# A change to a kernel

A Trainium2 kernel in raw Bass. Each change is traced through the code before it is run; then its result is given, and at the end why.

## The inputs

From the reference program:

~~~python
D_MODEL = 1024
BATCH = 1
SEQ = 1024
DEPTH = 1
DEC_BATCH = 8
DEC_SEQ = 8
PAST_LEN = 8192
PAGE_SIZE = 128
N_MEM = 256
MEM_HEADS = 4
MEM_DH = D_MODEL // MEM_HEADS
RET_HEADS = 4
RET_W = D_MODEL // 2
RET_DV = RET_W // RET_HEADS
RET_DK = RET_DV // 2
RET_QK = RET_HEADS * RET_DK
RET_CHUNK = 128
ROPE_BASE = 10000.0
RWKV_N = 64
RWKV_W = D_MODEL - RET_W
RWKV_HEADS = RWKV_W // RWKV_N
LORA_W = 64
LORA_A = 64
LORA_G = 128
LNX_EPS = 64e-5
N_RET_COLS = 2 * RET_QK + 2 * RET_W
N_RWKV_COLS = 3 * RWKV_W + LORA_W + LORA_A + LORA_G
N_IN_COLS = N_RET_COLS + N_RWKV_COLS
N_GROUPS = 4
EXP_PER_GROUP = 8
N_EXPERTS = N_GROUPS * EXP_PER_GROUP
TOP_K = 2
D_EXPERT = D_MODEL // 2
MOE_BLOCK = 128
EPS = 1e-6
kernel_name = 'hymba_retnet_rwkv7_hmoe_step'
~~~

The reference program's inputs, by name, type and shape:

~~~text
x_prompt: float32 [1, 1024, 1024]
x_sample: float32 [8, 8, 1024]
mem_prompt: float32 [1, 256, 1024]
state_ret: float32 [1, 8, 4, 64, 128]
state_rwkv: float32 [1, 8, 8, 64, 64]
state_shift: float32 [1, 8, 1792]
cache_mem_k: float32 [1, 8, 256, 4, 256]
cache_mem_v: float32 [1, 8, 256, 4, 256]
g_mix: float32 [1, 1024]
w_in: float32 [1, 1024, 3328]
ret_gn: float32 [1, 512]
rwkv_mu: float32 [1, 1792]
rwkv_w0: float32 [1, 512]
rwkv_w2: float32 [1, 64, 512]
rwkv_a0: float32 [1, 512]
rwkv_a2: float32 [1, 64, 512]
rwkv_g2: float32 [1, 128, 512]
rwkv_k_k: float32 [1, 512]
rwkv_k_a: float32 [1, 512]
rwkv_r_k: float32 [1, 8, 64]
rwkv_lnx_w: float32 [1, 512]
rwkv_lnx_b: float32 [1, 512]
w_out: float32 [1, 1024, 1024]
g_mem_q: float32 [1, 1024]
g_mem_kv: float32 [1, 1024]
w_mq: float32 [1, 1024, 1024]
w_mk: float32 [1, 1024, 1024]
w_mv: float32 [1, 1024, 1024]
w_mo: float32 [1, 1024, 1024]
g_ffn: float32 [1, 1024]
w_group_router: float32 [1, 1024, 4]
b_group_router: float32 [1, 4]
w_expert_router: float32 [1, 1024, 32]
b_expert_router: float32 [1, 32]
w_e_gate: float32 [1, 32, 1024, 512]
w_e_up: float32 [1, 32, 1024, 512]
w_e_down: float32 [1, 32, 512, 1024]
g_final: float32 [1024]
~~~

## The kernel

This version passes the check below. Parts that the changes do not touch are left out, as marked.

~~~python
from contextlib import ExitStack
import numpy as np
import concourse.bass as bass
from concourse import mybir
ALU = mybir.AluOpType
ACT = mybir.ActivationFunctionType
AX = mybir.AxisListType
F32 = mybir.dt.float32
I32 = mybir.dt.int32
U32 = mybir.dt.uint32
P = 128
D = 1024
KC = D // P
SEQ = 1024
DB, DS = 8, 8
NS = DB * DS
NT = SEQ // P
TILES = NT + 1
ROWS = TILES * P
PAST = 8192
NMEM, MH, MDH = 256, 4, 256
RH, RDK, RDV = 4, 64, 128
RQK, RW = RH * RDK, RH * RDV
WH, WN = 8, 64
WW = WH * WN
LW, LA, LG = 64, 64, 128
NRET = 2 * RQK + 2 * RW
NRW = 3 * WW + LW + LA + LG
NIN = NRET + NRW
NG, EPG = 4, 8
NE = NG * EPG
DE = 512
EPS = 1e-6
LNX_EPS = 64e-5
CH = 64
LEVELS = 6
CAP = P
A_MAX = 2 * (SEQ + NS)
NOVER = (A_MAX - 1) // P
NBLK = NE + NOVER
LEVELS_S = 3
# ... lines 42 to 97 left out
class Core:
# ... lines 99 to 104 left out
    def end_phase(self):
        self.nc.clear_and_free_semaphores(list(self.sems.values()))
        self.nc.all_engine_barrier()
        self.sems = {}
# ... lines 109 to 116 left out
        self.ident, self.i64 = sb("ident", [P, P]), sb("i64", [P, WN])
        self.lev = sb("lev", [P, LEVELS, CH])
        self.mset = sb("mset", [P, 2, 4, P])
        self.after = sb("after", [P, P])
# ... lines 121 to 123 left out
        rows = {"rwkv_r_k": d["rwkv_r_k"][0].rearrange("h n -> (h n)")}
# ... lines 125 to 129 left out
def phase_project(core, PS, odd_hi, odd_lo, w, mx):
    nc, d, sem = core.nc, core.dram, core.sem
    S_ = lambda n: sem("pj_" + n)
    F32R = mybir.dt.float32r
    CHUNKS = [(NRET + 448 * c, 448) for c in range(4)] + [(512 * c, 512) for c in range(3)]
    NCH = len(CHUNKS)
    shifted = lambda c: CHUNKS[c][0] >= NRET
    W, HALF, BUFS, MB = 512, KC // 2, 5, 3
# ... lines 138 to 151 left out
    with ExitStack() as ctx:
        sb = lambda n, s, t=F32: ctx.enter_context(nc.sbuf_tensor("pj_" + n, s, t))
        w_hi, w_lo = (sb("w_hi", [P, KC, W], F32R), odd_hi), (sb("w_lo", [P, KC, W], F32R), odd_lo)
        x_hi, x_lo = sb("x_hi", [P, TILES, KC, P], F32R), sb("x_lo", [P, NT, KC, P], F32R)
        xT, x = sb("xT", [P, 2, KC, P]), sb("x", [P, 2, D])
        out, pm, up = sb("out", [P, BUFS, W]), sb("pm", [P, MB, 448]), sb("up", [P, MB, 448])
        raw, tmp = sb("raw", [P, 448]), sb("tmp", [NS, W])
        mu, g, st = sb("mu", [P, NRW]), sb("g", [P, KC]), sb("st", [P, TILES, 3])
        expo = sb("expo", [P, 1])
# ... lines 161 to 164 left out
        with nc.Block() as block:
            @block.sync
            def _(sp):
# ... lines 168 to 180 left out
                def put(c, t):
                    m, (col, n) = moved(c, t), CHUNKS[c]
                    b, r = m % MB, rows_of(t)
                    cols = slice(col - NRET, col - NRET + n)
# ... lines 185 to 190 left out
                def bring(c, t):
                    m, (col, n) = moved(c, t), CHUNKS[c]
                    b, r = m % MB, rows_of(t)
                    to, cols = S_(f"up{b}"), slice(col - NRET, col - NRET + n)
# ... lines 195 to 203 left out
                def store(c, t):
                    n, (col, width) = number(c, t), CHUNKS[c]
                    if shifted(c):
                        sp.wait_ge(S_("added"), moved(c, t) + 1)
                    elif t < NT:
                        sp.wait_ge(S_("act_evicted"), act_evicted(c, t))
                    else:
                        sp.wait_ge(S_("dve_evicted"), dve_evicted(c, t))
                    sp.dma_start(d["proj"][t * P:t * P + rows_of(t), col:col + width], out[0:rows_of(t), n % BUFS, 0:width]).then_inc(S_(f"stored{n % BUFS}"), 16)
# ... lines 213 to 218 left out
                def load_rows(n):
                    t = n % TILES
                    for m in range(n - BUFS + 1, n + 1):
                        sp.wait_ge(S_(f"stored{m % BUFS}"), stores_of(m))
                    sp.dma_start(mx.pin[:, t], d["proj"][t * P:(t + 1) * P, :]).then_inc(S_("mixer_rows"), 16)
                    if t == 0:
                        sp.dma_start(mx.rope[:].rearrange("p a b c -> p (a b c)"), d["rope"][0:P, :]).then_inc(S_("mixer_rows"), 16)
# ... lines 226 to 273 left out
            def _(v):
                lk = Steps(v, S_("dve_own"))
                def w_low(c, k):
                    n = CHUNKS[c][1]
                    v.wait_ge(S_("w_high"), KC * c + k + 1)
                    src = piece(c, k // HALF)[:, k % HALF * n:(k % HALF + 1) * n]
                    v.scalar_tensor_tensor(w_lo[c % 2][:, k, 0:n], src, g[:, k:k + 1], as_f32(w_hi[c % 2][:, k, 0:n]), ALU.mult, ALU.subtract).then_inc(S_("w_split"), 1)
# ... lines 281 to 285 left out
                def shares(c, t, src, cols):
                    r, m, n = rows_of(t), moved(c, t), number(c, t)
                    rstd, width = st[0:r, t, 2:3], CHUNKS[c][1]
# ... lines 289 to 299 left out
                def evict(c, t):
                    n, (col, width) = number(c, t), CHUNKS[c]
                    cols = slice(col - NRET, col - NRET + width)
                    v.wait_ge(S_("projected"), n + 1)
                    v.wait_ge(S_("rstd"), t + 1)
                    src = PS[:, n % 8, 0:width]
# ... lines 306 to 346 left out
            def _(po):
# ... lines 348 to 351 left out
                    po.tensor_scalar(st[:, t, 1:2], st[:, t, 0:1], 1.0 / D, EPS, ALU.mult, ALU.add).then_inc(S_("ms"), 1)
                    po.wait_ge(S_("ms"), t + 1)
                    po.tensor_tensor(st[:, t, 2:3], st[:, t, 1:2], expo[:], ALU.pow).then_inc(S_("rstd"), 1)
# ... lines 355 to 362 left out
                        po.tensor_tensor(o, o, up[0:r, m % MB, 0:width], ALU.add).then_inc(S_("added"), 1)
            @block.scalar
            def _(act):
                def w_high(c, k):
# ... lines 367 to 370 left out
                    src = piece(c, k // HALF)[:, k % HALF * n:(k % HALF + 1) * n]
# ... lines 372 to 375 left out
                def square(t):
                    act.wait_ge(S_(f"x_loaded{t % 2}"), 16 * (t // 2 + 1))
                    act.activation(x[:, t % 2], x[:, t % 2], ACT.Square, accum_out=st[:, t, 0:1]).then_inc(S_("squares"), 1)
# ... lines 379 to 425 left out
            def _(pe):
# ... lines 427 to 446 left out
def phase_mixers(core, PS, mx):
# ... lines 448 to 451 left out
    PR, HP, RP = 2, WH // 2, RH // 2
# ... lines 453 to 455 left out
    with ExitStack() as ctx:
        sb = lambda n, s, t=F32: ctx.enter_context(nc.sbuf_tensor("mx_" + n, s, t))
        pin, rope, vec, wa, g2, ident, i64 = mx.pin, mx.rope, mx.vec, mx.wa, mx.g2, mx.ident, mx.i64
        lev, mset, after, chunk, dbias, cdec, seq, kdec = mx.lev, mx.mset, mx.after, mx.chunk, mx.dbias, mx.cdec, mx.seq, mx.kdec
        V_ = {n: vec[:, j, :] for j, n in enumerate(mx.names)}
        expo = sb("expo", [P, 8])
# ... lines 462 to 486 left out
        dg = pin[:, 1, 0:HP * DB * WN].rearrange("p (m b k) -> p m b k", m=HP, b=DB)
# ... lines 488 to 490 left out
        rows = [slice(0, CH), slice(CH, P)]
# ... lines 492 to 500 left out
        LAST = [LEVELS - 1, LEVELS_S - 1]
        S_ = lambda n: sem("mx_" + n)
        x_before = lambda i, l, g: 2 * (LEVELS - 1) * i + 2 * (l - 1) + g
        t_before = lambda i, l, g: 2 * LEVELS * i + 2 * l + g
        with nc.Block() as block:
            @block.sync
            def _(sp):
# ... lines 508 to 565 left out
            def _(v):
# ... lines 567 to 602 left out
                def operands(j):
                    st = stage[:, j % 2]
# ... lines 605 to 613 left out
                def ret_sum(j):
# ... lines 615 to 617 left out
                    v.tensor_scalar(str_[r, 1, :], str_[r, 0, :], 4.0 / RDV, 4.0 * EPS, ALU.mult, ALU.add).then_inc(S_("ret_sum"), 1)
# ... lines 619 to 746 left out
                ins.then_inc(S_("dg"), 1)
# ... lines 748 to 761 left out
            def _(po):
# ... lines 763 to 775 left out
                def key_pow(j):
                    po.wait_ge(S_("kk_sum"), j + 1)
                    po.tensor_tensor(stk[:, 2, :], stk[:, 1, :], expo[:], ALU.pow).then_inc(S_("kk_rn"), 1)
                def ret_pow(j):
                    po.wait_ge(S_("ret_sum"), j + 1)
                    po.tensor_tensor(str_[:, 2, :], str_[:, 1, :], expo[:, 0:RH], ALU.pow).then_inc(S_("ret_rn"), 1)
                def y_pow(i):
                    po.wait_ge(S_("y_sum"), i + 1)
                    po.tensor_tensor(sty[:, 4, :], sty[:, 3, :], expo[:], ALU.pow).then_inc(S_("y_rn"), 1)
# ... lines 785 to 803 left out
                po.memset(expo[:], -0.5).then_inc(S_("expo"), 1)
                po.wait_ge(S_("expo"), 1)
# ... lines 806 to 822 left out
            def _(act):
                def lora_act(j):
# ... lines 825 to 827 left out
                    act.activation(lora[:, 128:256], pin[:, j % 2, OH + 128:OH + 256], ACT.Tanh, scale=0.5).then_inc(S_("lora_act"), 1)
                def ret_tanh(j):
# ... lines 830 to 832 left out
                    act.activation(gr[:], pin[:, j % 2, OG:OG + RW], ACT.Tanh, scale=0.5).then_inc(S_("rg_tanh"), 1)
# ... lines 834 to 836 left out
                def key_square(j):
                    act.wait_ge(S_("kk_raw"), j + 1)
                    act.activation(t0[:], kk[:], ACT.Square).then_inc(S_("kk_squared"), 1)
                def rates(j):
                    act.wait_ge(S_("z_ready"), j + 1)
                    act.activation(sg[:], sg[:], ACT.Tanh, scale=0.5).then_inc(S_("z_tanh"), 1)
# ... lines 843 to 847 left out
                def decays(j):
# ... lines 849 to 860 left out
                    act.activation(pc[:, j % 2, :, 0:nch], PS[:, 5, 0:HP * nch].rearrange("p (m c) -> p m c", m=HP), ACT.Exp,
                                   bias=dbias[:, k, 3:4]).then_inc(S_("decays"), 1)
# ... lines 863 to 894 left out
                def y_square(i):
                    act.wait_ge(S_("y_centered"), i + 1)
                    act.activation(yq[:], y[:], ACT.Square).then_inc(S_("y_squared"), 1)
# ... lines 898 to 967 left out
            def _(pe):
# ... lines 969 to 996 left out
                def decays(j):
# ... lines 998 to 1005 left out
                    cols = chunk[:, 2:] if k else chunk[:, 0:2]
# ... lines 1007 to 1244 left out
                pe.wait_ge(S_("dg"), 1)
# ... lines 1246 to 1259 left out
def phase_attention(core, PS):
    nc, d, sem = core.nc, core.dram, core.sem
    S_ = lambda n: sem("at_" + n)
    F32R = mybir.dt.float32r
    NR = NG + NE
    SC = MDH ** -0.5
    MT = NMEM // P
    RING, PIECE = 3, 2
    NPC = KC // PIECE
    WK, WV, W_OUT, WQ, WO = range(5)
    NAMES = ("w_mk", "w_mv", "w_out", "w_mq", "w_mo")
    HB = 3
    with ExitStack() as ctx:
        sb = lambda n, s, t=F32: ctx.enter_context(nc.sbuf_tensor("at_" + n, s, t))
# ... lines 1274 to 1279 left out
        h, rows = sb("h", [P, HB, D]), sb("rows", [P, D])
        gf, wr = sb("gf", [P, D]), sb("wr", [P, KC, NR])
        br, lg, st = sb("br", [P, NR]), sb("lg", [P, NR]), sb("st", [P, 32])
        gkv, g, ident, expo = sb("gkv", [P, KC]), sb("g", [P, KC]), sb("ident", [P, P]), sb("expo", [P, 2])
# ... lines 1284 to 1301 left out
        with nc.Block() as block:
            @block.sync
            def _(sp):
                def load_piece(a, j):
                    n = piece(a, j)
                    if n >= RING:
                        sp.wait_ge(S_("split"), n - RING + 1)
                    src = d[NAMES[a]][0].rearrange("(c p) n -> p c n", p=P)[:, PIECE * j:PIECE * (j + 1), :]
                    sp.dma_start(ring[:, n % RING], src).then_inc(S_(f"raw{n % RING}"), 16)
# ... lines 1311 to 1318 left out
                def store_h1(t):
                    sp.wait_ge(S_("h1_ready"), t + 1)
                    sp.dma_start(d["h2"][t * P:(t + 1) * P, :], h[:, t % HB]).then_inc(S_(f"h_stored{t % HB}"), 16)
                def load_h1(i):
                    n = TILES + i
                    sp.wait_ge(S_(f"h_stored{n % HB}"), 16 * (n // HB))
                    sp.dma_start(h[:, n % HB], d["h2"][i * P:(i + 1) * P, :]).then_inc(S_(f"h_loaded{n % HB}"), 16)
                def store_h2(i):
                    n = TILES + i
                    sp.wait_ge(S_("h2_ready"), i + 1)
                    sp.dma_start(d["h2"][i * P:(i + 1) * P, :], h[:, n % HB]).then_inc(S_(f"h_stored{n % HB}"), 16)
# ... lines 1330 to 1337 left out
                sp.dma_start(ident[:], d["ident"]).then_inc(S_("small"), 16)
# ... lines 1339 to 1347 left out
                with nc.allow_non_contiguous_dma(reason="small"):
                    for dst, src in [(wr[:, :, 0:NG], d["w_group_router"][0].rearrange("(p c) n -> p c n", p=P)),
# ... lines 1350 to 1352 left out
                        sp.dma_start(dst, src).then_inc(S_("consts"), 16)
# ... lines 1354 to 1405 left out
            def _(po):
                po.memset(expo[:], -0.5).then_inc(S_("expo"), 1)
                po.wait_ge(S_("expo"), 1)
                po.wait_ge(S_("mem_ms"), 1)
                po.tensor_tensor(st[:, 8:10], st[:, 6:8], expo[:], ALU.pow).then_inc(S_("mem_rstd"), 1)
                def rstd_of(kind, par, count):
                    po.wait_ge(S_(kind + "_ms"), count)
                    po.tensor_tensor(rstd_c(par), ms_c(par), expo[:, 0:1], ALU.pow).then_inc(S_(kind + "_rstd"), 1)
# ... lines 1414 to 1423 left out
                for hd in range(MH):
                    dst = qz[:, 2 * hd:2 * hd + 2, :].rearrange("p c (b x) -> p c b x", x=MH * DS)[:, :, :, hd * DS:(hd + 1) * DS]
                    po.tensor_copy(dst, qT[:, 2 * hd:2 * hd + 2, 0:NS].rearrange("p c (b t) -> p c b t", t=DS)).then_inc(S_("qz"), 1)
                rstd_of("back", 1, TILES)
            @block.vector
            def _(v):
                lk = Steps(v, S_("dve"))
                def low(a, j):
# ... lines 1432 to 1435 left out
                    if a != WQ:
                        v.tensor_tensor(lo[:, ks, :], ring[:, n % RING], as_f32(hi[:, ks, :]), ALU.subtract).then_inc(S_("split"), 1)
# ... lines 1438 to 1441 left out
                    ins.then_inc(S_("split"), 1)
                def mean_square(src, scratch, sums, out):
                    lk(v.tensor_tensor_reduce(scratch, src, src, 1.0, 0.0, ALU.mult, ALU.add, sums))
                    return v.tensor_scalar(out, sums, 1.0 / D, EPS, ALU.mult, ALU.add)
# ... lines 1446 to 1469 left out
                def front(i):
# ... lines 1471 to 1476 left out
                    mean_square(h[:, n % HB], rows[:], st[:, 28:29], ms_c(0)).then_inc(S_("front_ms"), 1)
# ... lines 1478 to 1482 left out
                def h_low(i):
# ... lines 1484 to 1487 left out
                    v.tensor_tensor(to, two(h_bank(i))[:, :, 0:n], as_f32(a_hi[:, par, :, 0:n]), ALU.subtract).then_inc(S_("hT"), 1)
                def maxima(i, n, bank):
# ... lines 1490 to 1493 left out
                    src = PS[:, bank:bank + 2, :].rearrange("p a (b m) -> p (a b) m", m=NMEM)[:, 0:n, :]
                    lk(v.tensor_reduce(st[:, 12:12 + n], src, AX.X, ALU.max))
                    v.tensor_scalar(st[:, 16:16 + n], st[:, 12:12 + n], -SC, None, ALU.mult).then_inc(S_("nmax"), 1)
                def divide(i, n):
                    v.wait_ge(S_("exps"), i + 1)
                    lk(v.reciprocal(st[:, 24:24 + n], st[:, 20:20 + n]))
                    v.tensor_tensor(p[:, 0:n, :], p[:, 0:n, :], st[:, 24:24 + n].unsqueeze(2).to_broadcast([P, n, NMEM]), ALU.mult).then_inc(S_("p_ready"), 1)
# ... lines 1501 to 1515 left out
                def back_sum(i):
# ... lines 1517 to 1522 left out
                    mean_square(h[:, n % HB], hn[:], st[:, 29:30], ms_c(1)).then_inc(S_("back_ms"), 1)
# ... lines 1524 to 1532 left out
                v.tensor_scalar(st[:, 6:8], st[:, 10:12], 1.0 / D, EPS, ALU.mult, ALU.add).then_inc(S_("mem_ms"), 1)
# ... lines 1534 to 1552 left out
                v.tensor_scalar(Vm[:, 0], flat2(0), st[:, 8:9], None, ALU.mult).then_inc(S_("v_ready"), 1)
# ... lines 1554 to 1593 left out
                for gq in range(2):
                    v.wait_ge(S_("os_high"), 4 * gq + 4)
                    for hd in range(MH):
                        dst = slice(gq * NS // 2, (gq + 1) * NS // 2)
                        low = slice(NS + gq * NS // 2, NS + (gq + 1) * NS // 2)
                        v.tensor_tensor(o_hi[:, 2 * hd:2 * hd + 2, low].rearrange("p c (b t) -> p c b t", t=DS), own_head(hd, 6 * (1 - gq)),
                                        as_f32(o_hi[:, 2 * hd:2 * hd + 2, dst]).rearrange("p c (b t) -> p c b t", t=DS), ALU.subtract).then_inc(S_("os_low"), 1)
# ... lines 1601 to 1605 left out
            def _(act):
                def high(a, j):
                    n = piece(a, j)
                    hi = home[a % 2][0]
                    act.wait_ge(S_(f"raw{n % RING}"), 16 * (n // RING + 1))
# ... lines 1611 to 1641 left out
                def query_rows(i):
# ... lines 1643 to 1648 left out
                    if i < NT:
                        act.activation(rows[:], flat2(2), ACT.Copy, scale=rstd_c(0)).then_inc(S_("q_ready"), 1)
                    else:
                        act.wait_ge(S_("q_halves"), 1)
                        act.activation(rows[0:NS], rows[0:NS], ACT.Copy, scale=st[0:NS, 1:2]).then_inc(S_("q_ready"), 1)
                def query_turned(i):
# ... lines 1655 to 1657 left out
                    else:
                        act.wait_ge(S_("split"), NPC * 5)
# ... lines 1660 to 1662 left out
                def exps(i, n, bank):
# ... lines 1664 to 1666 left out
                    for j in range(n):
                        ins = act.activation(p[:, j, :], PS[:, bank + j // 2, j % 2 * NMEM:(j % 2 + 1) * NMEM], ACT.Exp,
                                             bias=st[:, 16 + j:17 + j], scale=SC, accum_out=st[:, 20 + j:21 + j])
# ... lines 1670 to 1692 left out
                for m in range(MT):
                    act.wait_ge(S_("wk_used"), NPC)
                    act.activation(mk[:, m], flat2(4 + 2 * m), ACT.Copy, scale=st[:, 8 + m:9 + m]).then_inc(S_("k_ready"), 1)
# ... lines 1696 to 1699 left out
                act.activation(Vm[:, 1], flat2(2), ACT.Copy, scale=st[:, 9:10]).then_inc(S_("v_ready"), 1)
# ... lines 1701 to 1719 left out
                for gq in range(2):
# ... lines 1721 to 1726 left out
                    for hd in range(MH):
                        dst = slice(gq * NS // 2, (gq + 1) * NS // 2)
                        act.copy(o_hi[:, 2 * hd:2 * hd + 2, dst].rearrange("p c (b t) -> p c b t", t=DS), own_head(hd, 6 * (1 - gq))).then_inc(S_("os_high"), 1)
# ... lines 1730 to 1745 left out
            def _(pe):
                def memory(a, j):
                    pe.wait_ge(S_("split"), piece(a, j) + 1)
# ... lines 1749 to 1761 left out
                def output(t):
# ... lines 1763 to 1767 left out
                    for j in range(NPC):
                        if t == 0:
                            pe.wait_ge(S_("split"), piece(W_OUT, j) + 1)
# ... lines 1771 to 1782 left out
                def queries(i):
                    par = (TILES + i) % 2
                    pe.wait_ge(S_("hT"), i + 1)
                    if i == 0:
                        pe.wait_ge(S_("h1_ready"), NT)
                        pe.wait_ge(S_("split"), NPC * WO)
# ... lines 1789 to 1823 left out
                def attend(i):
                    if i == 0:
                        pe.wait_ge(S_("split"), NPC * 5)
# ... lines 1827 to 1924 left out
PIECES = (("w_e_gate", 0), ("w_e_gate", 1), ("w_e_up", 0), ("w_e_up", 1), ("w_e_down", 0), ("w_e_down", 1))
PW = 2048
def expert_piece(d, j, n):
    name, half = PIECES[j]
    return d[name][0][bass.ds(n, 1)].rearrange("a (p c) m -> p (a c m)", p=P)[:, half * PW:half * PW + PW]
def phase_route(core, PS, dest, comb, slot_tok, over_info, raw):
    nc, d, sem = core.nc, core.dram, core.sem
    S_ = lambda n: sem("rt_" + n)
    NR = NG + NE
    NCNT = 2 * NE + NOVER + EPG + 8 + CAP + NBLK
    F32R = mybir.dt.float32r
    with ExitStack() as ctx:
        sb = lambda n, s, t=F32: ctx.enter_context(nc.sbuf_tensor("rt_" + n, s, t))
# ... lines 1938 to 1948 left out
        M, before = sb("M", [P, TILES, NE]), sb("before", [P, TILES + 1, NE])
# ... lines 1950 to 1958 left out
        with nc.Block() as block:
            @block.sync
            def _(sp):
                with nc.allow_non_contiguous_dma(reason="small"):
                    sp.dma_start(L[:], d["logits"].rearrange("(t p) n -> p t n", p=P)).then_inc(S_("in"), 16)
                for dst, src in ((masks[:], d["upper"]), (cnt_c[:], d["count"]), (valid[:], d["valid"]), (token[:], d["token"])):
                    sp.dma_start(dst, src).then_inc(S_("in"), 16)
                for j in range(len(PIECES)):
                    sp.dma_start(raw[:, j], expert_piece(d, j, 0)).then_inc(S_("weights"), 16)
                sp.wait_ge(S_("weights"), 96)
            @block.vector
            def _(v):
# ... lines 1971 to 2044 left out
                lk(v.tensor_copy(over_info[:], of[:]))
                v.wait_ge(S_("table"), 1)
                lk(v.tensor_copy(slot_tok[:], PS[:, 2, 0:NBLK]))
            @block.scalar
            def _(act):
# ... lines 2050 to 2054 left out
            def _(pe):
                pe.wait_ge(S_("ones"), 1)
                pe.wait_ge(S_("M_ready"), 1)
                pe.matmul(PS[:, 0, 0:TILES * NE], masks[:], M[:].rearrange("p t e -> p (t e)"), start=True, stop=False)
                pe.wait_ge(S_("before_ready"), 1)
                pe.matmul(PS[:, 0, 0:TILES * NE], ones[:], before[:, 0:TILES].rearrange("p t e -> p (t e)"), start=False, stop=True)
                pe.matmul(PS[:, 1, 0:NE], ones[:], before[:, TILES], start=True, stop=True).then_inc(S_("ranks"), 1)
                pe.wait_ge(S_("picked"), 1)
                n = 2 * TILES
# ... lines 2064 to 2070 stand in the diff
    HC = DE // P
    NP = len(PIECES)
    GU, DN = range(0, 4), range(4, 6)
    with ExitStack() as ctx:
        sb = lambda n, s, t=F32: ctx.enter_context(nc.sbuf_tensor("ex_" + n, s, t))
        x_hi, x_lo, wu_hi, wu_lo, wg_hi, wg_lo, wd_hi, wd_lo = split
# ... lines 2077 to 2083 stand in the diff
        idx = sb("idx", [P, 2], I32)
        e, h, y = sb("e", [P, DE]), sb("h", [P, DE]), sb("y", [P, 2, D])
        h_hi, h_lo = sb("h_hi", [P, HC, P], F32R), sb("h_lo", [P, HC, P], F32R)
        end_hi, end_lo = sb("end_hi", [P, HC, P], F32R), sb("end_lo", [P, HC, P], F32R)
        xT, hT = sb("xT", [P, KC, P]), sb("hT", [P, HC, P])
        ident = sb("ident", [P, P])
        GATE, UP, HT, OUT = 2, 3, 4, 5
        as_f32 = lambda ap: ap.bitcast(F32)
        LAST = NE - 1
        done_gu = lambda n, j: 6 * n - 1 + j
        done_dn = lambda n, j: NP * NE - 5 + j if is_last(n) else 6 * n + 5 + j
        is_last = lambda n: isinstance(n, int) and n == LAST
        h_split = lambda n: (end_hi, end_lo) if is_last(n) else (h_hi, h_lo)
        out_bank = lambda n: 0 if is_last(n) else OUT
        home = lambda j, n: j - 4 if is_last(n) and j in DN else j
        def over_blocks(eng, body):
            n_over = eng.value_load(over_info[0:1, NOVER:NOVER + 1], min_val=0, max_val=NOVER)
# ... lines 2101 to 2103 left out
        def turn_rows(pe, bf):
            for c in range(KC):
                ins = pe.transpose(PS[:, c // 4, c % 4 * P:c % 4 * P + P], xg[:, bf, c * P:(c + 1) * P], ident[:])
            return ins
        def turn_h(pe):
            for c in range(HC):
                ins = pe.transpose(PS[:, HT, c * P:(c + 1) * P], h[:, c * P:(c + 1) * P], ident[:])
# ... lines 2111 to 2113 left out
        def gated(v):
            return v.scalar_tensor_tensor(e[:], e[:], 1.0, PS[:, GATE, :], ALU.add, ALU.mult)
# ... lines 2116 to 2120 left out
        with nc.Block() as block:
            @block.sync
            def _(sp):
                sp.dma_start(ident[:], d["ident"]).then_inc(S_("ident"), 16)
                for j in range(NP):
                    sp.sem_inc(S_(f"w{j}"), 16)
                def load_gu(n, freed):
                    for j in GU:
                        sp.wait_ge(S_("w_split"), freed(j))
                        sp.dma_start(raw[:, j], expert_piece(d, j, n)).then_inc(S_(f"w{j}"), 16)
                def load_dn(n):
                    for j in DN:
                        sp.wait_ge(S_("w_split"), done_dn(n - 1, j))
                        sp.dma_start(raw[:, j], expert_piece(d, j, n)).then_inc(S_(f"w{j}"), 16)
                load_gu(1, lambda j: j + 1)
# ... lines 2136 to 2157 stand in the diff
                def gather(n, bf):
                    po.tensor_copy(idx[:, bf:bf + 1], slot_tok[:, bass.ds(n, 1)]).then_inc(S_("idx"), 1)
                    po.wait_ge(S_("idx"), n + 1)
                    po.sem_inc(S_("passed"), 1)
                    po.indirect_dma_start(xg[:, bf], None, d["hn"], bass.IndirectOffsetOnAxis(ap=idx[:, bf:bf + 1], axis=0)).then_inc(S_(f"rows{bf}"), 16)
                for n in range(2):
# ... lines 2164 to 2170 left out
                def over(j):
                    po.wait_ge(S_("ov_turned"), j)
                    po.tensor_copy(idx[:, 0:1], slot_tok[:, bass.ds(j + NE, 1)]).then_inc(S_("ov_idx"), 1)
                    po.wait_ge(S_("ov_idx"), j + 1)
                    po.sem_inc(S_("passed"), 1)
                    po.indirect_dma_start(xg[:, 0], None, d["hn"], bass.IndirectOffsetOnAxis(ap=idx[:, 0:1], axis=0)).then_inc(S_("ov_rows"), 16)
                    po.wait_ge(S_("ov_finished"), j + 1)
                over_blocks(po, over)
                for par in range(2):
                    po.wait_ge(S_(f"y_stored{par}"), 16 * (NE // 2) + 16)
# ... lines 2181 to 2192 stand in the diff
                def three(out, xs, ws, first, final):
                    for i, (a, b) in enumerate(((xs[0], ws[0]), (xs[0], ws[1]), (xs[1], ws[0]))):
                        ins = pe.matmul(out, a, b, start=first and i == 0, stop=final and i == 2)
                    return ins
                def gate_up_piece(j, par, count):
                    pe.wait_ge(S_("w_split"), count)
                    for k in range(4):
                        c = 4 * (j % 2) + k
                        cols = slice(k * DE, (k + 1) * DE)
                        ins = three(PS[:, GATE + j // 2, :], (x_hi[:, par, c, :], x_lo[:, par, c, :]), (w_hi(j)[:, cols], w_lo(j)[:, cols]),
                                    c == 0, c == KC - 1)
                    ins.then_inc(S_("w_used"), 1)
                def down_piece(n, j):
                    pe.wait_ge(S_("w_split"), done_dn(n, j))
                    hi, lo = h_split(n)
                    w = home(j, n)
                    for k in range(2):
                        c = 2 * (j - 4) + k
                        for hf in range(2):
                            cols = slice(k * D + hf * 512, k * D + hf * 512 + 512)
                            ins = three(PS[:, out_bank(n) + hf, :], (hi[:, c, :], lo[:, c, :]), (w_hi(w)[:, cols], w_lo(w)[:, cols]),
                                        c == 0, c == HC - 1)
                    ins.then_inc(S_("w_used"), 1)
# ... lines 2216 to 2227 left out
                def step(n, par, it_next, first=False, final=False):
                    count = (lambda j: j + 1) if first else (lambda j: done_gu(n, j))
# ... lines 2230 to 2232 left out
                    for j in (0, 1):
                        gate_up_piece(j, par, count(j))
                    if not first:
                        turn_h(pe).then_inc(S_("h_turned"), 1)
                    if not final:
                        turn_x(it_next, 1 - par)
                    for j in (2, 3):
                        gate_up_piece(j, par, count(j))
                    if not first:
                        pe.wait_ge(S_("y"), n)
                        downs(n - 1, turn_last if final else None)
# ... lines 2244 to 2250 left out
                step(NE - 1, 1, 0, final=True)
                downs(NE - 1)
                def over(j):
                    pe.wait_ge(S_("ov_rows"), 16 * j + 16)
                    pe.wait_ge(S_("ov_h"), j)
                    turn_rows(pe, 0).then_inc(S_("ov_turned"), 1)
                    pe.wait_ge(S_("ov_xT"), j + 1)
# ... lines 2258 to 2264 stand in the diff
                    turn_h(pe).then_inc(S_("ov_ht"), 1)
                    pe.wait_ge(S_("ov_hT"), j + 1)
# ... lines 2267 to 2277 stand in the diff
                    v.wait_ge(S_("w_high"), count)
                    w = home(j, n)
                    v.tensor_tensor(w_lo(w), raw[:, j], as_f32(w_hi(w)), ALU.subtract).then_inc(S_("w_split"), 1)
                def rows_low(n, par):
                    v.wait_ge(S_("x_hi"), n + 1)
                    v.tensor_tensor(x_lo[:, par], rows_in(), as_f32(x_hi[:, par]), ALU.subtract).then_inc(S_("x_lo"), 1)
# ... lines 2284 to 2290 left out
                def hidden_of(n, count):
                    v.wait_ge(S_("gated"), n + 1)
                    v.wait_ge(S_("w_used"), count)
                    hidden(v).then_inc(S_("h"), 1)
                def step(n, par, first=False, final=False):
                    if not final:
                        for j in (0, 1):
                            low(j, done_gu(n + 1, j))
# ... lines 2299 to 2301 left out
                    if not final:
# ... lines 2303 to 2305 left out
                    if final:
                        low(4, done_dn(n, 4), n)
                        hidden_of(n, done_gu(n, 3))
                        hidden_low(n)
                        low(5, done_dn(n, 5), n)
                        return
                    hidden_of(n, 4 if first else done_gu(n, 3))
                    for j in DN:
                        low(j, done_dn(n, j))
# ... lines 2315 to 2325 left out
                step(NE - 1, 1, final=True)
                def over(j):
                    v.wait_ge(S_("ov_tanh"), j + 1)
                    gated(v).then_inc(S_("ov_gated"), 1)
                    v.wait_ge(S_("ov_gated"), j + 1)
                    hidden(v).then_inc(S_("ov_h"), 1)
# ... lines 2332 to 2361 stand in the diff
                    act.wait_ge(S_(f"w{j}"), 16 * loads)
                    if free is not None:
                        act.wait_ge(S_("w_used"), free)
                    act.copy(w_hi(home(j, n)), raw[:, j]).then_inc(S_("w_high"), 1)
                def rows_high(it, bf):
                    act.wait_ge(S_(f"rows_used{bf}"), it + 1)
                    act.copy(x_hi[:, bf], rows_in()).then_inc(S_("x_hi"), 1)
                def tanh(n, count):
                    act.wait_ge(S_("w_used"), count)
                    act.activation(e[:], PS[:, GATE, :], ACT.Tanh, scale=0.5).then_inc(S_("tanh"), 1)
# ... lines 2372 to 2374 left out
                def out(n, par, stored):
                    act.wait_ge(S_("w_used"), done_dn(n, 5))
                    act.wait_ge(S_(f"y_stored{par}"), stored)
                    act.copy(y[:, par], rows_out(n)).then_inc(S_("y"), 1)
                    act.wait_ge(S_("y"), n + 2)
                    act.dma_start(d["blocks"][bass.ds(n * P, P), :], y[:, par]).then_inc(S_(f"y_stored{par}"), 16)
                def step(n, par, it_next, stored, first=False, final=False):
                    free = (lambda j: j + 1) if first else (lambda j: done_gu(n, j))
                    if not final:
                        for j in (0, 1):
                            high(j, n + 2, free=free(j))
                    tanh(n, 2 if first else done_gu(n, 1))
# ... lines 2387 to 2416 left out
                step(NE - 1, 1, 0, 16 * (NE // 2), final=True)
                out(NE - 1, 1, 16 * (NE // 2))
                def over(j):
                    act.wait_ge(S_("y_stored0"), 16 * (NE // 2) + 16)
                    act.wait_ge(S_("ov_turned"), j + 1)
                    act.copy(xT[:], rows_in()).then_inc(S_("ov_xT"), 1)
                    act.wait_ge(S_("ov_gu"), j + 1)
                    act.activation(e[:], PS[:, GATE, :], ACT.Tanh, scale=0.5).then_inc(S_("ov_tanh"), 1)
                    act.wait_ge(S_("ov_d"), j + 1)
                    act.copy(y[:, 0], rows_out()).then_inc(S_("ov_y"), 1)
                    act.wait_ge(S_("ov_y"), j + 1)
                    act.dma_start(d["blocks"][bass.ds(j * P + NE * P, P), :], y[:, 0]).then_inc(S_("ov_stored"), 16)
# ... lines 2429 to 2437 stand in the diff
        PS = ctx.enter_context(nc.psum_tensor("banks", [P, 8, 512], F32))
        F32R = mybir.dt.float32r
        with ExitStack() as mixing:
            with ExitStack() as weights:
                sb = lambda n, s, t=F32: weights.enter_context(nc.sbuf_tensor("pj_" + n, s, t))
                odd_hi, odd_lo, w = sb("odd_hi", [P, KC, 512], F32R), sb("odd_lo", [P, KC, 512], F32R), sb("w", [P, 3, KC // 2 * 512])
            mx = MixerInputs(lambda n, s, t=F32: mixing.enter_context(nc.sbuf_tensor("mx_" + n, s, t)))
            mixing.enter_context(nc.sbuf_tensor("mx_rest", [P, 512], F32))
            phase_project(core, PS, odd_hi, odd_lo, w, mx)
            core.end_phase()
            phase_mixers(core, PS, mx)
            core.end_phase()
        phase_attention(core, PS)
        core.end_phase()
        sb = lambda n, s, t: ctx.enter_context(nc.sbuf_tensor("moe_" + n, s, t))
        dest, comb = sb("dest", [P, 2, TILES], I32), sb("comb", [P, 2, TILES], F32)
        slot_tok, over_info = sb("slot_tok", [P, NBLK], I32), sb("over_info", [P, NOVER + 1], I32)
# ... lines 2455 to 2466 stand in the diff
INPUTS = ["w_in", "g_mix"]
OUTPUTS = [
    ("y_p", (SEQ, D)), ("y_s", (NS, D)),
    ("out_ret_p", (RH, RDK, RDV)), ("out_rwkv_p", (WH, WN, WN)), ("out_shift_p", (1, NRW)),
    ("out_ret_s", (DB, RH, RDK, RDV)), ("out_rwkv_s", (DB, WH, WN, WN)), ("out_shift_s", (DB, NRW)),
    ("out_mk", (NMEM, D)), ("out_mv", (NMEM, D)),
# ... lines 2473 to 2480 left out
def arrays_of(inputs):
    a = {k: np.ascontiguousarray(v) for k, v in inputs.items() if k not in ("x_prompt", "x_sample")}
    x = np.zeros((ROWS + P, D), np.float32)
    x[:SEQ] = inputs["x_prompt"][0]
    x[SEQ:SEQ + NS] = np.asarray(inputs["x_sample"]).reshape(NS, D)
    a["x"] = x
    a["xT"] = np.ascontiguousarray(x[:ROWS].reshape(TILES, P, KC, P).transpose(3, 0, 2, 1))
# ... lines 2488 to 2511 left out
~~~

## The check

Each version is built for the chip and then run in the instruction-level simulator with its race detector on. The run must end, and the outputs must be finite and agree with the reference within bounds. A version can fail by a data race, a semaphore race, a deadlock, NaN or inf, wrong values, a read of memory that it has not written, or a refusal by the build. The simulator fills memory that was never written with NaN and refuses most reads of bytes that still belong to an earlier tile.

## Change 1, to the kernel above

~~~diff
--- before.py
+++ after.py
@@ -2064,7 +2064,7 @@
                 for i in range(n):
                     ins = pe.matmul(PS[:, 2, 0:NBLK], at_slot[:, i, :], of_block[:, i, :], start=i == 0, stop=i == n - 1)
                 ins.then_inc(S_("table"), 1)
-def phase_experts(core, PS, slot_tok, over_info, dest, comb, raw, split, final):
+def phase_experts(core, PS, slot_tok, over_info, dest, comb, raw, over_raw, split, final):
     nc, d, sem = core.nc, core.dram, core.sem
     S_ = lambda n: sem("ex_" + n)
     F32R = mybir.dt.float32r
@@ -2077,7 +2077,12 @@
         h_rows, g_rows, y1, y2 = final
         expo, st = sb("expo", [P, 1]), sb("st", [P, TILES, 3])
         rows = [P if t < NT else NS for t in range(TILES)]
-        BEHIND = 5
+        ON_PE = (1, 3, 5, 7)
+        ROOTS = (0, 2, 1, 4, 3, 6, 5, 8, 7)
+        ACT_LAST, DVE_LAST = (0, 2, 1, 3), (4, 6, 5, 8, 7)
+        pair_of = lambda t: PS[:, 2 * ON_PE.index(t):2 * ON_PE.index(t) + 2, :].rearrange("p a n -> p (a n)")
+        sum_of = lambda t: pair_of(t) if t in ON_PE else h_rows[0:rows[t], t]
+        dg = sb("dg", [P, len(ON_PE), 2, P])
         HIGH, LOW = (wg_hi, wu_hi, wd_hi), (wg_lo, wu_lo, wd_lo)
         w_hi, w_lo = (lambda j: HIGH[j // 2][:, j % 2]), (lambda j: LOW[j // 2][:, j % 2])
         xg = sb("xg", [P, 2, D])
@@ -2136,22 +2141,33 @@
                 with sp.Fori(2, NE) as n:
                     load_gu(n, lambda j: done_gu(n - 1, j))
                     load_dn(n - 1)
+                def load_rows(tiles):
+                    for t in tiles:
+                        sp.dma_start(h_rows[:, t], d["h2"][t * P:(t + 1) * P, :]).then_inc(S_("h_rows"), 16)
+                for j in GU:
+                    sp.wait_ge(S_("w_split"), done_gu(LAST, j))
+                    load_rows((2 * j, 2 * j + 1))
                 load_dn(NE - 1)
-                sp.wait_ge(S_("w_used"), done_gu(LAST, GU[-1]))
-                for t in range(TILES):
-                    sp.dma_start(h_rows[:, t], d["h2"][t * P:(t + 1) * P, :]).then_inc(S_("h_rows"), 16)
+                sp.wait_ge(S_("w_split"), done_dn(LAST, 4))
+                load_rows((TILES - 1,))
                 sp.dma_start(g_rows[:], wide_row(d["g_final"], D)).then_inc(S_("h_rows"), 16)
                 sp.wait_ge(S_("w_split"), NP * NE)
+                sp.wait_ge(S_("w_used"), NP * NE)
                 def over(j):
                     n = sp.value_load(over_info[0:1, bass.ds(j, 1)], min_val=0, max_val=NE - 1)
                     sp.wait_ge(S_("ov_d"), j)
                     for i in range(NP):
-                        sp.dma_start(raw[:, i], expert_piece(d, i, n)).then_inc(S_("ov_w"), 16)
+                        sp.dma_start(over_raw[:, i], expert_piece(d, i, n)).then_inc(S_("ov_w"), 16)
                 over_blocks(sp, over)
-                for t in range(TILES):
-                    sp.wait_ge(S_("out"), t + 1)
+                def store(t, src, done, count):
+                    sp.wait_ge(S_(done), count)
                     dst = d["y_p"][t * P:(t + 1) * P, :] if t < NT else d["y_s"]
-                    sp.dma_start(dst, h_rows[0:rows[t], t]).then_inc(S_("stored"), 16)
+                    sp.dma_start(dst, src[0:rows[t], t]).then_inc(S_("stored"), 16)
+                for t in (0, 2, 1, 4, 3, 6, 5, 8, 7):
+                    if t in ACT_LAST:
+                        store(t, y1, "act_out", ACT_LAST.index(t) + 1)
+                    else:
+                        store(t, h_rows, "out", DVE_LAST.index(t) + 1)
                 sp.wait_ge(S_("stored"), 16 * TILES)
             @block.gpsimd
             def _(po):
@@ -2181,12 +2197,12 @@
                 for t in range(TILES):
                     for k, y in enumerate((y1, y2)):
                         po.indirect_dma_start(y[0:rows[t], t], None, d["blocks"],
-                                              bass.IndirectOffsetOnAxis(ap=dest[0:rows[t], k, t:t + 1], axis=0)).then_inc(S_(f"y{t}"), 16)
+                                              bass.IndirectOffsetOnAxis(ap=dest[0:rows[t], k, t:t + 1], axis=0)).then_inc(S_(f"y{k}_{t}"), 16)
                 po.memset(expo[:], -0.5).then_inc(S_("expo"), 1)
                 po.wait_ge(S_("expo"), 1)
-                for t in range(TILES):
-                    po.wait_ge(S_("ms"), t + 1)
-                    po.tensor_tensor(st[:, t, 2:3], st[:, t, 1:2], expo[:], ALU.pow).then_inc(S_("rstd"), 1)
+                for n, t in enumerate(ROOTS):
+                    po.wait_ge(S_("squares"), n + 1)
+                    po.scalar_tensor_tensor(st[:, t, 2:3], st[:, t, 0:1], EPS, expo[:], ALU.add, ALU.pow).then_inc(S_("rstd"), 1)
             @block.tensor
             def _(pe):
                 pe.wait_ge(S_("ident"), 16)
@@ -2258,7 +2274,7 @@
                     pe.wait_ge(S_("ov_w"), 16 * NP * j + 16 * NP)
                     for bank in (GATE, UP):
                         for c in range(KC):
-                            ins = pe.matmul(PS[:, bank, :], xT[:, c, :], raw[:, 2 * (bank - GATE) + c // 4, c % 4 * DE:(c % 4 + 1) * DE],
+                            ins = pe.matmul(PS[:, bank, :], xT[:, c, :], over_raw[:, 2 * (bank - GATE) + c // 4, c % 4 * DE:(c % 4 + 1) * DE],
                                             start=c == 0, stop=c == KC - 1)
                     ins.then_inc(S_("ov_gu"), 1)
                     pe.wait_ge(S_("ov_h"), j + 1)
@@ -2267,11 +2283,22 @@
                     pe.wait_ge(S_("ov_y"), j)
                     for hf in range(2):
                         for c in range(HC):
-                            ins = pe.matmul(PS[:, OUT + hf, :], hT[:, c, :], raw[:, 4 + c // 2, c % 2 * D + hf * 512:c % 2 * D + hf * 512 + 512],
+                            ins = pe.matmul(PS[:, OUT + hf, :], hT[:, c, :], over_raw[:, 4 + c // 2, c % 2 * D + hf * 512:c % 2 * D + hf * 512 + 512],
                                             start=c == 0, stop=c == HC - 1)
                     ins.then_inc(S_("ov_d"), 1)
                 pe.wait_ge(S_("y"), NE + 1)
                 over_blocks(pe, over)
+                pe.wait_ge(S_("h_rows"), 16 * (TILES + 1))
+                pe.wait_ge(S_("dg"), 2 * len(ON_PE))
+                for n, t in enumerate(ON_PE):
+                    halves = [slice(hf * 512, hf * 512 + 512) for hf in range(2)]
+                    for cols in halves:
+                        pe.matmul(pair_of(t)[:, cols], ident[:], h_rows[:, t, cols], start=True, stop=False)
+                    for k, y in enumerate((y1, y2)):
+                        pe.wait_ge(S_(f"y{k}_{t}"), 16)
+                        for cols in halves:
+                            ins = pe.matmul(pair_of(t)[:, cols], dg[:, n, k, :], y[:, t, cols], start=False, stop=k == 1)
+                    ins.then_inc(S_("summed"), 1)
             @block.vector
             def _(v):
                 def low(j, count, n=None):
@@ -2332,30 +2359,42 @@
                     v.wait_ge(S_("ov_ht"), j + 1)
                     v.wait_ge(S_("ov_d"), j)
                     v.tensor_copy(hT[:], h_in()).then_inc(S_("ov_hT"), 1)
+                for n, t in enumerate(ON_PE):
+                    for k in range(2):
+                        v.tensor_scalar(dg[:, n, k, :], ident[:], comb[:, k, t:t + 1], None, ALU.mult).then_inc(S_("dg"), 1)
                 over_blocks(v, over)
                 lk = Steps(v, S_("dve"))
                 def add(t):
                     r = slice(0, rows[t])
-                    v.wait_ge(S_(f"y{t}"), 32)
+                    v.wait_ge(S_(f"y0_{t}"), 16)
                     lk(v.scalar_tensor_tensor(h_rows[r, t], y1[r, t], comb[r, 0, t:t + 1], h_rows[r, t], ALU.mult, ALU.add))
-                    v.scalar_tensor_tensor(h_rows[r, t], y2[r, t], comb[r, 1, t:t + 1], h_rows[r, t], ALU.mult, ALU.add).then_inc(S_("added"), 1)
-                def mean_square(t):
-                    v.wait_ge(S_("squares"), t + 1)
-                    v.tensor_scalar(st[:, t, 1:2], st[:, t, 0:1], 1.0 / D, EPS, ALU.mult, ALU.add).then_inc(S_("ms"), 1)
+                    v.wait_ge(S_(f"y1_{t}"), 16)
+                    v.scalar_tensor_tensor(h_rows[r, t], y2[r, t], comb[r, 1, t:t + 1], h_rows[r, t], ALU.mult, ALU.add).then_inc(S_(f"added{t}"), 1)
+                def gained(t):
+                    if t in ON_PE:
+                        v.wait_ge(S_("summed"), ON_PE.index(t) + 1)
+                    else:
+                        v.wait_ge(S_(f"added{t}"), 1)
+                    v.tensor_tensor(y1[:, t], sum_of(t), g_rows[:], ALU.mult).then_inc(S_("gained"), 1)
                 def scaled(t):
                     r = slice(0, rows[t])
-                    v.wait_ge(S_("rstd"), t + 1)
-                    v.scalar_tensor_tensor(h_rows[r, t], h_rows[r, t], st[r, t, 2:3], g_rows[r], ALU.mult, ALU.mult).then_inc(S_("out"), 1)
+                    v.wait_ge(S_("rstd"), ROOTS.index(t) + 1)
+                    v.scalar_tensor_tensor(h_rows[r, t], sum_of(t), st[r, t, 2:3], g_rows[r], ALU.mult, ALU.mult).then_inc(S_("out"), 1)
                 v.wait_ge(S_("h_rows"), 16 * (TILES + 1))
-                for t in range(TILES):
-                    add(t)
-                    if t >= 1:
-                        mean_square(t - 1)
-                    if t >= BEHIND:
-                        scaled(t - BEHIND)
-                mean_square(TILES - 1)
-                for t in range(TILES - BEHIND, TILES):
-                    scaled(t)
+                add(0)
+                gained(0)
+                add(2)
+                gained(2)
+                gained(1)
+                add(4)
+                gained(3)
+                add(6)
+                scaled(4)
+                add(8)
+                scaled(6)
+                scaled(5)
+                scaled(8)
+                scaled(7)
             @block.scalar
             def _(act):
                 def high(j, loads, free=None, n=None):
@@ -2429,9 +2468,26 @@
                     act.wait_ge(S_("ov_stored"), 16 * j + 16)
                     act.sem_inc(S_("ov_finished"), 1)
                 over_blocks(act, over)
-                for t in range(TILES):
-                    act.wait_ge(S_("added"), t + 1)
-                    act.activation(y1[:, t], h_rows[:, t], ACT.Square, accum_out=st[:, t, 0:1]).then_inc(S_("squares"), 1)
+                def square(t):
+                    if t in ON_PE:
+                        act.wait_ge(S_("summed"), ON_PE.index(t) + 1)
+                    else:
+                        act.wait_ge(S_(f"added{t}"), 1)
+                    act.activation(y2[0:rows[t], t], sum_of(t), ACT.Square, scale=D ** -0.5, accum_out=st[0:rows[t], t, 0:1]).then_inc(S_("squares"), 1)
+                def scaled(t):
+                    act.wait_ge(S_("rstd"), ROOTS.index(t) + 1)
+                    act.wait_ge(S_("gained"), ACT_LAST.index(t) + 1)
+                    act.activation(y1[:, t], y1[:, t], ACT.Copy, scale=st[:, t, 2:3]).then_inc(S_("act_out"), 1)
+                for t in ROOTS[0:5]:
+                    square(t)
+                scaled(0)
+                scaled(2)
+                square(6)
+                scaled(1)
+                square(5)
+                scaled(3)
+                square(8)
+                square(7)
 def build(nc, dram):
     with ExitStack() as ctx:
         core = Core(nc, ctx, dram)
@@ -2455,12 +2511,16 @@
         with ExitStack() as weights:
             split = [weights.enter_context(nc.sbuf_tensor("ex_" + n, [P, 2, KC, P], F32R)) for n in ("x_hi", "x_lo")]
             split += [weights.enter_context(nc.sbuf_tensor("ex_" + n, [P, 2, PW], F32R)) for n in ("wu_hi", "wu_lo", "wg_hi", "wg_lo", "wd_hi", "wd_lo")]
-        final = sb("h_rows", [P, TILES, D], F32), sb("g_rows", [P, D], F32), sb("y1", [P, TILES, D], F32), sb("y2", [P, TILES, D], F32)
-        with ExitStack() as experts:
-            raw = experts.enter_context(nc.sbuf_tensor("moe_raw", [P, len(PIECES), PW], F32))
-            phase_route(core, PS, dest, comb, slot_tok, over_info, raw)
-            core.end_phase()
-            phase_experts(core, PS, slot_tok, over_info, dest, comb, raw, split, final)
+            raw = weights.enter_context(nc.sbuf_tensor("moe_raw", [P, len(PIECES), PW], F32))
+        with ExitStack() as weights:
+            over_raw = weights.enter_context(nc.sbuf_tensor("moe_over_raw", [P, len(PIECES), PW], F32))
+        y1, y2 = sb("y1", [P, TILES, D], F32), sb("y2", [P, TILES, D], F32)
+        sb("rest", [P, 28 - 2 * TILES, D], F32)
+        h_rows, g_rows = sb("h_rows", [P, TILES, D], F32), sb("g_rows", [P, D], F32)
+        sb("rest2", [P, 12 - TILES - 1, D], F32)
+        phase_route(core, PS, dest, comb, slot_tok, over_info, raw)
+        core.end_phase()
+        phase_experts(core, PS, slot_tok, over_info, dest, comb, raw, over_raw, split, (h_rows, g_rows, y1, y2))
 SCRATCH = {"proj": ((ROWS, NIN), F32), "mu_shift": ((DB, NRW), F32), "pm": ((ROWS + 8, NRW), F32), "mixed": ((ROWS, D), F32), "h2": ((ROWS, D), F32),
            "hn": ((ROWS, D), F32), "logits": ((ROWS, NG + NE), F32),
            "blocks": ((NBLK * P, D), F32)}
~~~

### Trace

1. Hunks in order.
   - Signature: gains `over_raw`.
   - Constants: `BEHIND` goes. `ON_PE`, `ROOTS`, `ACT_LAST`, `DVE_LAST`, `pair_of` (PSUM banks 0-7), `sum_of` and `dg` (4 KiB) arrive.
   - SP: early `h_rows` loads, a new `w_used` wait, overflow weights into `over_raw`, stores from `y1` or `h_rows`.
   - Pool: semaphores `y{k}_{t}`; `scalar_tensor_tensor` makes the root, waiting on `squares`.
   - PE: overflow reads `over_raw`; tiles 1, 3, 5, 7 are summed in PSUM.
   - DVE: `dg`, `add`, `gained`, `scaled`.
   - ACT: `square` on `rows[t]` partitions, and `scaled`.
   - Build: memory relaid.

2. Layout, in KiB from the common base. `split` takes 8+8+6*16 = 112, and `raw` lies at 112..160. `over_raw` lies at 0..48, `y1` at 0..36, `y2` at 36..72, `rest` (10 rows) at 72..112, `h_rows` at 112..148, `g_rows` at 148..152, `rest2` at 152..160. The held total of 160 equals the old 112+48. The printed expert tensors, `dg` included, add about 38.5, so about 199 of 208 is used. Space closes.

3. Does an early row load overwrite `raw` still in use? Piece j covers 112+8j..120+8j, which is tiles 2j and 2j+1. SP waits for `done_gu(LAST, j)` = 185+j. `low` increments `w_split` after reading `raw[:, j]`, and it waits on `w_high`, so ACT has read it too. The last GU load is for n=31, so nothing refills pieces 0..3. Tile 8 and `g_rows` cover piece 4 and wait for `done_dn(LAST, 4)` = 192-5+4 = 191. Piece 5 is covered by `rest2` only. This closes.

4. Does SP starve anyone by waiting before `load_dn(NE - 1)`? Counts 185..188 come from expert 31's gate and up pieces, loaded in the Fori's last trip. `load_dn(31)` needs 189 and 190 in any case, from expert 30's down pieces, whose load was also issued in that trip. No cycle.

5. Does `over_raw` (0..48) hit `x_hi`, `x_lo`, `wu_hi` or `wu_lo` in use? The added `sp.wait_ge(S_("w_used"), NP * NE)` demands 192 = 32*(4+2) piece increments, all of PE's weight use. `w_split` 192 covers the DVE writes. Closed.

6. Do the `y1`/`y2` gathers hit live weights? Pool waits for both `y_stored` at 16*16+16, and `out(31)` follows `w_used` 192. With overflow, Pool waits for `ov_finished` j+1 on each trip, which follows `ov_stored` and hence `ov_d`. The gathers then have the bytes to themselves.

7. PE banks. Tile 1 uses 0-1, tile 3 uses 2-3, tile 5 uses 4-5, tile 7 uses 6-7. The first product into 0-1 follows `pe.wait_ge(S_("y"), NE + 1)`, so `out(31)` has read bank 0-1; in an overflow trip PE waited for `ov_xT`. Could tile 5 overwrite bank 5 while the last overflow's `rows_out()` copy reads it? PE passed `y0_1` first, and that gather is issued only after `ov_finished`, which follows `ov_y`. Each bank gets start=True on the identity product, then two accumulations. Groups share no bank. The operands are `h_rows` (160 = 16*10 DMAs: 8+1+1), `dg` (8 increments) and each `y{k}_{t}`. All are waited.

8. `dg` reads `ident` on DVE, which has no direct wait printed on "ident". PE waits for it before any work, and DVE has waited on `w_used` many times, so the order is transitive. `comb` comes from the phase before, past `end_phase`.

9. Counts. ACT squares 0,2,1,4,3,6,5,8,7, which equals `ROOTS`, and Pool takes the same order. `gained` runs 0,2,1,3, equal to `ACT_LAST`; ACT scales 0,2,1,3. DVE scales 4,6,5,8,7, equal to `DVE_LAST`. SP's index waits match. `squares` for 6, 5, 8, 7 sit after `scaled(0)`, `scaled(2)`, `scaled(1)` and `scaled(3)`. Those need roots 1, 2, 3, 5 and gains 1..4, which come from tiles already squared and from DVE before `scaled(4)`. `scaled(4)` needs root 4, one of the first five. No deadlock.

10. Hazards on the new buffers. `gained(t)` overwrites `y1[:, t]` after `added{t}` or `summed`, so both readers are finished. `square` overwrites `y2` behind the same waits. `scaled(5)` overwrites `h_rows[:, 5]` after rstd, which follows `summed`. ACT's in-place scaling waits on `gained`, and the store waits on `act_out`. The two sums in `add` are separated by `lk`.

11. Arithmetic. Square with scale 1024**-0.5 accumulates the mean; adding EPS and then pow -0.5 is the old root. y*root*g equals y*g*root. The PE sum uses fp32 operands and diagonal weights; no reduced dtype enters.

12. Two engines read one bank: `gained(1)` on DVE and `square(1)` on ACT both wait only for `summed` 1, likewise tile 3. The Trainium skill's PSUM page says reads against reads on one bank and quadrant also collide on the chip. That is a real hardware hazard. It is no data race in the usual sense, since neither access writes; whether the detector flags it is not shown. It stays open as a possible B. For tiles 5 and 7 the rstd wait orders DVE behind ACT.

13. Tile 8. ACT now writes `st[0:64, 8, 0:1]`, while Pool reads `st[:, 8, 0:1]` on 128 partitions. The former version wrote all 128. Partitions 64..127 of that column have no printed writer in this phase. Their results go to `st[64:, 8, 2:3]`, which `scaled(8)` with r = 0:64 never reads, so no output changes. Whether the physical bytes, just above 160 KiB, were filled by an earlier phase depends on omitted allocations; phase_route's tensors start at the same base and probably cover them. If never written, this is a G; if the bytes still belong to an earlier phase's tensor, the read is refused as well, whatever their value. Also open.

14. Pool `scalar_tensor_tensor` has SBUF operands only, and `pow` and `add` already run on Pool. The Trainium skill does not say whether this form is refused there. ACT and DVE PSUM reads have one PSUM operand each. The change brings 27 new semaphores and drops 11, with no evident exhaustion.

15. Weighing. The ordering, counts, aliasing and values all close. The riskiest new access is the row load into `raw`'s bytes, closed by `sp.wait_ge(S_("w_split"), done_gu(LAST, j))`. What remains is the unwritten half-column of tile 8 (G) and the shared bank reads (B). Neither reaches an output value in the simulator by the printed lines. The forecast is a narrow pass, with the tile 8 column the first place to look if it fails.

Verdict before the run: it passes the check (chance of passing: 62 in 100).

### Result

The version was refused by the build.

~~~text
ValueError: I-13596: Engine Pool is invalid for TensorScalarPtr instruction. Must be DVE. A scalar_tensor_tensor runs only on the Vector engine (DVE), and the compiler refuses the program. Use nc.vector.scalar_tensor_tensor
  line 2540, in program: build(nc, dram)
  line 2523, in build: phase_experts(core, PS, slot_tok, over_info, dest, comb, raw, over_raw, split, (h_rows, g_rows, y1, y2))
  line 2172, in phase_experts: @block.gpsimd
  line 2205, in _: po.scalar_tensor_tensor(st[:, t, 2:3], st[:, t, 0:1], EPS, expo[:], ALU.add, ALU.pow).then_inc(S_("rstd"), 1)
~~~

## Trying a fix

The build refuses `po.scalar_tensor_tensor(st[:, t, 2:3], ...)`, line 2205 inside the `@block.gpsimd` of line 2172: the message allows that instruction only on DVE. The change replaced DVE's `mean_square` and Pool's `pow` with this one Pool instruction; step 14 left its legality open. Every other printed `scalar_tensor_tensor` is issued by `v`. A repair can supply (mean + EPS) ** -0.5 in instructions that Pool takes. Staying on Pool keeps DVE's new order. `phase_project` already has the pair: `po.tensor_scalar` with `ALU.mult, ALU.add`, a wait on `ms`, then `po.tensor_tensor` with `ALU.pow`. ACT already puts the mean in column 0, so the factor is 1.0. The same lines also read 128 partitions of tile 8, where `square(8)` writes only `rows[8]` = 64; the replacement names `rows[t]` partitions.

~~~diff
--- before.py
+++ after.py
@@ -2203,5 +2203,8 @@
                 for n, t in enumerate(ROOTS):
                     po.wait_ge(S_("squares"), n + 1)
-                    po.scalar_tensor_tensor(st[:, t, 2:3], st[:, t, 0:1], EPS, expo[:], ALU.add, ALU.pow).then_inc(S_("rstd"), 1)
+                    r = slice(0, rows[t])
+                    po.tensor_scalar(st[r, t, 1:2], st[r, t, 0:1], 1.0, EPS, ALU.mult, ALU.add).then_inc(S_("ms"), 1)
+                    po.wait_ge(S_("ms"), n + 1)
+                    po.tensor_tensor(st[r, t, 2:3], st[r, t, 1:2], expo[r], ALU.pow).then_inc(S_("rstd"), 1)
             @block.tensor
             def _(pe):
~~~

Both Pool instructions have forms that the passing kernel uses on Pool. Column 1 of `st` is free after the change, and `ms` rises to n + 1 before each `pow` reads it; `rstd` still rises once per tile in `ROOTS` order. Limiting tile 8 to 64 partitions leaves every reader covered. One semaphore is added, no memory. The remaining risk is a fault hidden by the refusal: the shared PSUM reads of step 12, or an ordering in left-out lines. Chance of passing: 73 in 100.

The patched version failed with a data race.

~~~text
PsumBankConflict: PSUM bank conflict (core 0): Activation READ(banks) and the earlier DVE READ(banks) both use PSUM bank 0, partitions 0-31, and nothing orders them: the earlier instruction is DVE instruction #1299 and engine Activation is only synchronized with DVE instructions through #1297. Two engines may not access one 2048-byte PSUM bank within the same 32-partition quadrant at the same time, reads included and whether or not their bytes overlap (here partitions 0-127 on DVE and 0-127 on Activation): the bank is one single-ported RAM per partition and the hardware does not arbitrate. On trn2 the NEFF runs to completion and NRT reports TRAINIUM_NC_ERROR_TYPE_PSUM_COLLISION (NRT_EXEC_COMPLETED_WITH_ERR, code 1004), a colliding read can return corrupted data and a colliding Activation or DVE write is mostly dropped; measured for every pairing of a PE write, an Activation read or write and a DVE read or write in one block, clean across quadrants and across banks. Order the two with a semaphore wait, or put them on different banks. (neuron-cc's scheduler fences such pairs, in a pass
~~~

### A second try, on top of the first

The build refusal is gone, so the first cause held; a second fault that it hid now shows, the one step 12 left open. The message, cut at its end, names DVE instruction #1299 and an Activation read, both on bank 0, with Activation synchronized only through #1297. By count, #1297 is the second sum of `add(2)`, #1298 `gained(2)` and #1299 `gained(1)`. `square(1)` follows `square(2)`, which waited for `added2`; both readers of tile 1 then wait only for `summed` 1. Tile 3 has the same slip on banks 2-3. A repair has to order the two reads. In `gained`, a DVE wait for `squares` at `ROOTS.index(t) + 1` gives 3 for tile 1 and 5 for tile 3. The reverse order would make Pool's roots wait for `gained` too.

~~~diff
--- before.py
+++ after.py
@@ -2377,4 +2377,5 @@
                     if t in ON_PE:
                         v.wait_ge(S_("summed"), ON_PE.index(t) + 1)
+                        v.wait_ge(S_("squares"), ROOTS.index(t) + 1)
                     else:
                         v.wait_ge(S_(f"added{t}"), 1)
~~~

The wait puts both DVE reads behind ACT's reads; tiles 5 and 7 already have that order through `rstd`. It adds no cycle: `squares` 3 needs `added0`, `added2` and `summed` 1, and `squares` 5 needs also `added4` and `summed` 2, while DVE issues `add(4)` before `gained(3)`. No semaphore or memory is added. The remaining risk is another ordering, or a value fault, in the closing stage, which the race stopped short of checking. Chance of passing: 85 in 100.

The patched version passed the check.

The run confirms that the patched version builds and that the bank conflict is gone; it was not run on a chip. The patch cures both faults. It gives up Pool's one-instruction root and lets `gained(1)` and `gained(3)` start only after ACT's squares of the same tiles. The kept `summed` wait in `gained` is now redundant, since `squares` implies it. The limit to `rows[t]` partitions was never tested alone.

## Why change 1 failed

The opcode and the engine are judged together: `scalar_tensor_tensor` is for DVE, whatever its ALU operations, operand shapes or semaphores. The rule comes from the refusal itself. Before the change Pool's part of the root was only a `tensor_tensor` with `ALU.pow`, and DVE did the scaling and the epsilon.

The second rule is that of the PSUM bank. Two engines may not use one bank in the same 32-partition quadrant unless something orders them, reads included. A common wait on the producer orders each reader after PE and leaves the two readers unordered. Before the change the closing stage kept its sums in `h_rows`, in SBUF, so its readers met no bank rule.

On a chip. The build refuses this version, so no program exists and nothing reaches a chip.

The trace in hindsight. Step 14 stood on the right line and let it go. It argued from the fact that "`pow` and `add` already run on Pool", and step 15 then left the question out of its list of what remains. The two operations were known on Pool, but the instruction was not: Pool's printed arithmetic before the change is `tensor_scalar` and `tensor_tensor`. A first use of an opcode on an engine, with no support for it, should have weighed heavily toward a refusal by the build.

Step 12 found the second fault and its exact places, tiles 1 and 3, and rightly cleared tiles 5 and 7. It left open whether the detector would flag two reads, and step 15 still forecast a pass. Step 15's claim that the ordering closes is false for those two pairs of reads. The run after the first try settles it: the check reports that pair as a conflict.

Step 13's full-height read of tile 8 is gone from the patched version, where Pool uses `r`. No run shows what the checker would have said of it.

Step 3's counts are right: `done_gu(LAST, j)` is 185+j, and `done_dn(LAST, 4)` is 192-5+4 = 191 because `is_last` selects the first formula, which the step used without saying so.

To carry over. When a change moves or fuses arithmetic into an instruction new to its engine, check the instruction and engine as a pair; the ALU operations being in use there already proves nothing. When a change moves a result into PSUM, order readers on different engines against each other too where they use the same bank and 32-partition quadrant, since a shared wait on the producer does not.
